# A change to a kernel

A Trainium2 kernel in raw Bass for eight cores. Each change is traced through the code before it is run; then its result is given, and at the end why.

## The inputs

From the reference program:

~~~python
D_MODEL = 1024
BATCH = 4
SEQ = 4096
DEPTH = 1
D_PLE = 256
D_MIX = 2 * D_MODEL
D_SSM = D_MIX // 2
D_CONF = D_MIX - D_SSM
SSM_HEAD_DIM = 64
SSM_HEADS = D_SSM // SSM_HEAD_DIM
SSM_GROUPS = 2
SSM_HPG = SSM_HEADS // SSM_GROUPS
SSM_STATE = 128
SSM_CONV_K = 4
CHUNK = 128
CONF_K = 31
LN_EPS = 1e-5
RMS_EPS = 1e-5
COLS = (D_SSM,
        D_SSM,
        SSM_GROUPS * SSM_STATE,
        SSM_GROUPS * SSM_STATE,
        SSM_HEADS,
        2 * D_CONF,
        D_CONF)
D_IN_PROJ = sum(COLS)
SPLITS = tuple(int(s) for s in np.cumsum(COLS)[:-1])
DEEPNORM_ALPHA = (2.0 * DEPTH) ** 0.25
DEEPNORM_BETA = (8.0 * DEPTH) ** -0.25
def setup_inputs(seed: int = 0) -> dict:
    key = jax.random.key(seed)
    ks = jax.random.split(key, 26)
    nrm = jax.random.normal
    f32 = jnp.float32
    x = nrm(ks[0], (BATCH, SEQ, D_MODEL), f32)
    p = nrm(ks[1], (DEPTH, BATCH, SEQ, D_PLE), f32)
    ln_emb_g = 1.0 + 0.02 * nrm(ks[2], (D_MODEL,), f32)
    ln_emb_b = 0.02 * nrm(ks[3], (D_MODEL,), f32)
    w_in = nrm(ks[4], (DEPTH, D_MODEL, D_IN_PROJ), f32) * D_MODEL ** -0.5
    d_xbc = D_SSM + 2 * SSM_GROUPS * SSM_STATE
    ssm_conv_w = nrm(ks[5], (DEPTH, SSM_CONV_K, d_xbc), f32) * SSM_CONV_K ** -0.5
    ssm_conv_b = 0.02 * nrm(ks[6], (DEPTH, d_xbc), f32)
    dt0 = jnp.exp(jax.random.uniform(ks[7], (DEPTH, SSM_HEADS), f32, np.log(1e-3), np.log(1e-1)))
    dt_bias = dt0 + jnp.log(-jnp.expm1(-dt0))
    a_log = jnp.log(jax.random.uniform(ks[8], (DEPTH, SSM_HEADS), f32, 1.0, 16.0))
    d_skip = 1.0 + 0.1 * nrm(ks[9], (DEPTH, SSM_HEADS), f32)
    ssm_norm_g = 1.0 + 0.02 * nrm(ks[10], (DEPTH, D_SSM), f32)
    b_glu = 0.02 * nrm(ks[11], (DEPTH, 2 * D_CONF), f32)
    conf_conv_w = nrm(ks[12], (DEPTH, CONF_K, D_CONF), f32) * CONF_K ** -0.5
    conf_conv_b = 0.02 * nrm(ks[13], (DEPTH, D_CONF), f32)
    conf_ln_g = 1.0 + 0.02 * nrm(ks[14], (DEPTH, D_CONF), f32)
    conf_ln_b = 0.02 * nrm(ks[15], (DEPTH, D_CONF), f32)
    w_out = nrm(ks[16], (DEPTH, D_MIX, D_MODEL), f32) * (DEEPNORM_BETA * (2.0 / (D_MIX + D_MODEL)) ** 0.5)
    b_out = 0.02 * nrm(ks[17], (DEPTH, D_MODEL), f32)
    ln1_g = 1.0 + 0.02 * nrm(ks[18], (DEPTH, D_MODEL), f32)
    ln1_b = 0.02 * nrm(ks[19], (DEPTH, D_MODEL), f32)
    w_ple_gate = nrm(ks[20], (DEPTH, D_MODEL, D_MODEL), f32) * D_MODEL ** -0.5
    w_ple_proj = nrm(ks[21], (DEPTH, D_PLE, D_MODEL), f32) * (DEEPNORM_BETA * (2.0 / (D_PLE + D_MODEL)) ** 0.5)
    ln2_g = 1.0 + 0.02 * nrm(ks[22], (DEPTH, D_MODEL), f32)
    ln2_b = 0.02 * nrm(ks[23], (DEPTH, D_MODEL), f32)
    return {"x": x, "p": p, "ln_emb_g": ln_emb_g, "ln_emb_b": ln_emb_b, "w_in": w_in,
            "ssm_conv_w": ssm_conv_w, "ssm_conv_b": ssm_conv_b, "dt_bias": dt_bias,
            "a_log": a_log, "d_skip": d_skip, "ssm_norm_g": ssm_norm_g, "b_glu": b_glu,
            "conf_conv_w": conf_conv_w, "conf_conv_b": conf_conv_b, "conf_ln_g": conf_ln_g,
            "conf_ln_b": conf_ln_b, "w_out": w_out, "b_out": b_out, "ln1_g": ln1_g,
            "ln1_b": ln1_b, "w_ple_gate": w_ple_gate, "w_ple_proj": w_ple_proj,
            "ln2_g": ln2_g, "ln2_b": ln2_b}
~~~

## The kernel

This version passes the check below. Parts that the changes do not touch are left out, as marked.

~~~python
import numpy as np
from contextlib import ExitStack
import concourse.bass as bass
import concourse.mybir as mybir
from concourse.bass_utils import run_bass_kernel_spmd
F32 = mybir.dt.float32
BF16 = mybir.dt.bfloat16
I32 = mybir.dt.int32
AF = mybir.ActivationFunctionType
ALU = mybir.AluOpType
D_MODEL = 1024
SEQ = 4096
# ... lines 13 to 33 left out
def seed_rsqrt(e, ve, y, n):
    return e.tensor_scalar(out=y[:, 0:n].bitcast(I32), in0=ve[:, 0:n].bitcast(I32), scalar1=-0.5, scalar2=MAGIC, op0=ALU.mult,
                           op1=ALU.add)
def newton(e, tk, ve, y, tb, n):
    for it in range(2):
# ... lines 39 to 42 left out
        tk.mark(e.tensor_scalar(out=tb[:, 0:n], in0=tb[:, 0:n], scalar1=-0.5, scalar2=1.5, op0=ALU.mult, op1=ALU.add))
# ... lines 44 to 49 left out
def newton_stt(e, tk, ve, y, tb, n):
    for it in range(2):
# ... lines 52 to 55 left out
        last = e.scalar_tensor_tensor(out=y[:, 0:n], in0=tb[:, 0:n], scalar=1.5, in1=y[:, 0:n], op0=ALU.add, op1=ALU.mult)
# ... lines 57 to 79 left out
def phase_ssd(nc, g):
# ... lines 81 to 135 left out
    def N(name):
        return newsem(nc, sems, "A_" + name)
    const_ld, xin_ld = N("const_ld"), [N(f"xin_ld{j}") for j in range(6)]
    wx_ld, wb_ld, wc_ld, wdt_ld, wz_ld = [N(f"wx_ld{j}") for j in range(4)], N("wb_ld"), N("wc_ld"), N("wdt_ld"), N("wz_ld")
    ident, konst, dg4, dDk, rk, abc_ok, dh_ok = N("ident"), N("konst"), N("dg4"), N("dDk"), N("rk"), N("abc_ok"), N("dh_ok")
    st_ok, rs_ok, xn_ok, lnT, hT_ok, hal_cp = N("st_ok"), N("rs_ok"), N("xn_ok"), N("lnT"), N("hT_ok"), N("hal_cp")
    pj, raw_ok, conv, xc_ok, zd, gz_ok = N("pj"), N("raw_ok"), N("conv"), N("xc_ok"), N("zd"), N("gz_ok")
    dtr, v_ok, e_ok, adt_ok, cum, exi_ok, ex_ok = N("dtr"), N("v_ok"), N("e_ok"), N("adt_ok"), N("cum"), N("exi_ok"), N("ex_ok")
    dec_ok, wpre_ok, chl, chl_ok = N("dec_ok"), N("wpre_ok"), N("chl"), N("chl_ok")
    t3_ok, t3_st, L_ld, R_ld = N("t3_ok"), N("t3_st"), N("L_ld"), [N("R_ld0"), N("R_ld1")]
    xT, bT, xdt_ok, xdd_ok, btm_ok, cbm_ok = N("xT"), N("bT"), N("xdt_ok"), N("xdd_ok"), N("btm_ok"), N("cbm_ok")
    seg, lq_ok, mt_ok, yoff, yo_ev, yd, yt_ok = N("seg"), N("lq_ok"), N("mt_ok"), N("yoff"), N("yo_ev"), N("yd"), N("yt_ok")
    snew, sdec, sadd, sbf_ok = N("snew"), N("sdec"), N("sadd"), N("sbf_ok")
    ytg, ss_ok, rms_ok, yn_ok, ynT, ys_ok, ys_st = N("ytg"), N("ss_ok"), N("rms_ok"), N("yn_ok"), N("ynT"), N("ys_ok"), [N("ys_st0"), N("ys_st1")]
    yn_last = N("yn_last")
    gb, ga, hb, sg_ok, s1_ok, u_ok, u_st = N("gb"), N("ga"), N("hb"), N("sg_ok"), N("s1_ok"), N("u_ok"), [N("u_st0"), N("u_st1")]
    sgh_ok, uh_ok, uh_st = N("sgh_ok"), N("uh_ok"), [N("uh_st0"), N("uh_st1")]
    tkd, tkp, tka = Tick(N("dve_chain")), Tick(N("pool_chain")), Tick(N("act_chain"))
# ... lines 154 to 246 left out
    def pool(e):
# ... lines 248 to 257 left out
        e.tensor_copy(out=g.identb[:, :], in_=g.identf[:, :]).then_inc(ident, 1)
# ... lines 259 to 312 left out
        e.tensor_scalar(out=NEGM[:, :, :], in0=U[:, :].unsqueeze(1).to_broadcast([128, 4, 128]), scalar1=30000.0, scalar2=-30000.0,
                        op0=ALU.mult, op1=ALU.add).then_inc(rk, 1)
# ... lines 315 to 330 left out
        for s in range(5, 9):
            if s == 5:
# ... lines 333 to 336 left out
                tkp.mark(e.tensor_tensor(out=d32, in0=g.identf[:, 0:32], in1=g.identf[:, 32:64], op=ALU.add))
                tkp.wait(e)
                tkp.mark(e.tensor_tensor(out=d32, in0=d32, in1=g.identf[:, 64:96], op=ALU.add))
                tkp.wait(e)
                tkp.mark(e.tensor_tensor(out=d32, in0=d32, in1=g.identf[:, 96:128], op=ALU.add))
# ... lines 342 to 346 left out
            for h in range(2):
# ... lines 348 to 385 left out
                tkp.mark(e.tensor_scalar(out=rve[:, :], in0=ss[pr % 2][:, :], scalar1=1.0 / 512.0, scalar2=RMS_EPS,
                                         op0=ALU.mult, op1=ALU.add))
# ... lines 388 to 403 left out
    def dve(e):
# ... lines 405 to 414 left out
        def hT_evac(r):
# ... lines 416 to 423 left out
            for k in range(8):
                ins = e.tensor_scalar(out=g.hT[:, q % 4, k, (r % 2) * 256:(r % 2) * 256 + 256].rearrange("p (a t) -> p a t", a=2),
                                      in0=src[:, :, k, :], scalar1=g.g0fm[:, k:k + 1], scalar2=g.b0fm[:, k:k + 1],
                                      op0=ALU.mult, op1=ALU.add)
            ins.then_inc(hT_ok, 1)
        def raw_ev(n):
# ... lines 430 to 438 left out
            elif m < 10 or q > 4:
# ... lines 440 to 449 left out
        def soft_a(src, n, c0):
            k = n // 16
            tkd.wait(e)
            tkd.mark(e.tensor_tensor(out=v3(v_[:, 0:n], k), in0=v3(src, k), in1=dtb[:, :].unsqueeze(1).to_broadcast([128, k, 16]),
                                     op=ALU.add))
# ... lines 455 to 458 left out
        def soft_b1(n):
# ... lines 460 to 467 left out
            tkd.mark(e.tensor_scalar(out=p_[:, 0:n], in0=w_[:, 0:n], scalar1=1.0 / 11.0, scalar2=1.0 / 9.0,
                                     op0=ALU.mult, op1=ALU.add))
# ... lines 470 to 478 left out
        def soft_b4(dst, n):
# ... lines 480 to 484 left out
            tkd.mark(e.scalar_tensor_tensor(out=dst[:, 0:n], in0=p_[:, 0:n], scalar=2.0, in1=v_[:, 0:n], op0=ALU.mult,
                                            op1=ALU.add))
# ... lines 487 to 516 left out
        def xdd_pre(c):
# ... lines 518 to 520 left out
            e.tensor_tensor(out=v3(xdd[c % 2][:, :]), in0=v3(g.psb(2)[:, :]), in1=bc(wpre[:, c * 16:(c + 1) * 16], 64),
                            op=ALU.mult).then_inc(xdd_ok, 1)
        def xdt_ev(c):
# ... lines 524 to 529 left out
            e.tensor_tensor(out=v3(xdt[c % 2][:, :]), in0=v3(g.psb(2)[:, :]),
                            in1=bc(dtq[q % 2][:, (c % 4) * 16:(c % 4) * 16 + 16], 64), op=ALU.mult).then_inc(xdt_ok, 1)
        def bcb_ev(c):
# ... lines 533 to 537 left out
            tkd.mark(e.tensor_copy(out=B_tm[c % 2][:, :], in_=g.psb(3)[:, 0:256]))
# ... lines 539 to 563 left out
        def yd_add(c):
            mi = c - 16
            for gg in range(2):
# ... lines 567 to 569 left out
                e.tensor_tensor(out=yt[c % 2][:, sl], in0=yt[c % 2][:, sl], in1=g.PS[6 + gg][:, :],
                                op=ALU.add).then_inc(yt_ok, 1)
        def s_add(c):
            mi = c - 16
            e.wait_ge(sdec, mi + 1)
            for gg in range(2):
                e.wait_ge(snew, 32 + 2 * mi + gg + 1)
                sl = slice(gg * 512, (gg + 1) * 512)
                e.tensor_tensor(out=S[:, sl], in0=S[:, sl], in1=g.PS[4 + gg][:, :], op=ALU.add).then_inc(sadd, 1)
        def glu(i):
# ... lines 580 to 589 left out
            e.scalar_tensor_tensor(out=u_fm[i % 2], in0=g.PS[1][:, :].rearrange("p (t f) -> p f t", f=4), scalar=g.bga[:, i:i + 1],
                                   in1=sgA.rearrange("p (t f) -> p f t", f=4), op0=ALU.add, op1=ALU.mult).then_inc(u_ok, 1)
        def halo_glu(i):
# ... lines 593 to 597 left out
            tkd.mark(e.scalar_tensor_tensor(out=sgh, in0=g.PS[3][:, 416:448], scalar=g.bga[:, i:i + 1], in1=sgh, op0=ALU.add,
# ... lines 599 to 615 left out
        for n in range(NB):
# ... lines 617 to 633 left out
            if n == 17:
# ... lines 635 to 637 left out
                for d in (1, 2, 4, 8):
                    tkd.wait(e)
                    ins = e.tensor_tensor(out=p_[:, 0:256 - 16 * d], in0=p_[:, 0:256 - 16 * d], in1=p_[:, 16 * d:256], op=ALU.add)
# ... lines 641 to 733 left out
        tkd.mark(e.tensor_scalar(out=rve[:, :], in0=ss[1][:, :], scalar1=1.0 / 512.0, scalar2=RMS_EPS, op0=ALU.mult, op1=ALU.add))
# ... lines 735 to 746 left out
    def act(e):
# ... lines 748 to 784 left out
        def btm(c):
# ... lines 786 to 788 left out
            e.activation(out=B_tm[c % 2][:, :], in_=g.psb(3)[:, 0:256], func=AF.Copy).then_inc(btm_ok, 1)
# ... lines 790 to 798 left out
        def sbf(mi):
# ... lines 800 to 802 left out
            e.activation(out=Sbf[:, :], in_=S[:, :], func=AF.Copy).then_inc(sbf_ok, 1)
# ... lines 804 to 814 left out
        def ys_ev(c):
# ... lines 816 to 819 left out
            e.activation(out=ysT[c % 2][:, :, :], in_=g.psb(2)[:, :].rearrange("p (a b) -> p a b", a=8),
                         func=AF.Copy).then_inc(ys_ok, 1)
# ... lines 822 to 929 left out
        for gg in range(2):
            ins = e.activation(out=yn[0][:, gg * 512:(gg + 1) * 512], in_=yt[0][:, gg * 512:(gg + 1) * 512], func=AF.Copy,
# ... lines 932 to 936 left out
    def pe(e):
        cnt = {"z": 0}
        def ln_T(r):
# ... lines 940 to 942 left out
            for a in range(2):
                for k in range(8):
                    ins = e.transpose(out=g.psb(4 + a)[:, k * 128:(k + 1) * 128], in_=xn[r % 2][:, a, k * 128:(k + 1) * 128],
                                      identity=g.identb[:, :])
# ... lines 947 to 999 left out
        def x_T(c):
            q, j = c // 4, c % 4
            for ct in range(8):
                ins = e.transpose(out=g.psb(2)[:, ct * 128:(ct + 1) * 128], in_=XC(q)[:, ct, j * 128:(j + 1) * 128],
                                  identity=g.identb[:, :])
            ins.then_inc(xT, 1)
        def b_T(c):
            q, j = c // 4, c % 4
            for b in range(2):
                ins = e.transpose(out=g.psb(3)[:, b * 128:(b + 1) * 128], in_=XC(q)[:, 8 + b, j * 128:(j + 1) * 128],
                                  identity=g.identb[:, :])
# ... lines 1011 to 1036 left out
        def segm(c, qq):
# ... lines 1038 to 1049 left out
            e.matmul(g.PS[4 + n % 2][:, :], lhsT=g.identb[:, :], rhs=NEGM[:, :, :].rearrange("p a b -> p (a b)"), start=True,
# ... lines 1051 to 1092 left out
        def yn_T(c):
# ... lines 1094 to 1101 left out
            for ct in range(8):
                ins = e.transpose(out=g.psb(2)[:, ct * 128:(ct + 1) * 128], in_=yn[c % 2][:, ct * 128:(ct + 1) * 128],
                                  identity=g.identb[:, :])
# ... lines 1105 to 1224 left out
                    if h == 0:
                        dt_raw(s)
                    else:
                        cums(s)
                segm(c1, 2)
                segm(c1, 3)
                if c0 >= 18:
                    yn_T(c0 - 1)
                if P:
                    convo(b)
                y_off(c0)
                if P:
                    z_unit(s, *zo[0])
                    convo(b + 1)
                y_diag(c0)
                if P:
                    z_unit(s, *zo[1])
                    convo(b + 2)
                if s == 8:
                    glu(3 * h + 1)
                if c0 < 31:
                    s_new(c0)
                if s == 8:
                    glu(3 * h + 2)
                if P:
                    proj(b + 3)
                    cnt["raw"] = b + 4
                    z_unit(s, *zo[2])
                    convo(b + 3)
                y_off(c1)
                if P:
                    proj(b + 4)
                    cnt["raw"] = b + 5
                y_diag(c1)
                if P:
                    convo(b + 4)
                    z_unit(s, *zo[3])
                if c1 < 31:
                    s_new(c1)
                if P:
                    proj(b + 5)
                    cnt["raw"] = b + 6
                    convo(b + 5)
        glu(6)
        glu(7)
        yn_T(30)
        yn_T(31)
    with nc.Block() as block:
        block.sync(sp)
        block.gpsimd(pool)
        block.vector(dve)
        block.scalar(act)
        block.tensor(pe)
    end_phase(nc, sems)
    st.close()
def phase_conf(nc, g):
    st = ExitStack()
    sems = []
    Wb, Wa = g.W1, g.W2
    Wcg = sb(nc, st, "Wcg", [128, 8, 1024], BF16)
    W31 = sb(nc, st, "W31", [128, 32, 8, 32, 4], BF16)
    W0 = sb(nc, st, "W0", [128, 32, 32, 2], BF16)
    ut = g.ut
    cvo = sb(nc, st, "cvo", [128, 4, 1024], F32)
    nn = [sb(nc, st, f"nn{j}", [128, 1024], F32) for j in range(2)]
    u_fm = [sb(nc, st, f"u_fm{j}", [128, 4, 128], BF16) for j in range(2)]
    sg = g.xq[:, :, :].rearrange("p a b -> p (a b)")[:, 4352:5376].bitcast(F32)
    gy = [sb(nc, st, f"gy{j}", [128, 1024], BF16) for j in range(2)]
    CB, CG, CL = (sb(nc, st, n, [128, 1024], F32) for n in ("CB", "CG", "CL"))
    bga, bgb = g.bga, g.bgb
    bst = [sb(nc, st, f"bstB{j}", [128, 2, 6], F32) for j in range(4)]
    mv = sb(nc, st, "mvB", [128, 4, 2], F32)
    ve, tb = sb(nc, st, "veB", [128, 4], F32), sb(nc, st, "tbB", [128, 4], F32)
    lr, ln = sb(nc, st, "lrB", [128, 4], F32), sb(nc, st, "lnB", [128, 4], F32)
    def N(name):
        return newsem(nc, sems, "B_" + name)
    cb_ld, bc_ld = N("cb_ld"), N("bc_ld")
    wg_ld = [N(f"wg_ld{j}") for j in range(2)]
    w31_d = N("w31_d")
    gb, ga, sg_ok, u_ok, u_st = N("gb"), N("ga"), N("sg_ok"), N("u_ok"), [N("u_st0"), N("u_st1")]
# ... lines 1305 to 1310 stand in the diff
    def sp(e):
        def store_u(qq, i):
            P = 8 * (qq - 1) + i
            e.wait_ge(u_ok, P + 1)
            e.dma_start(out=g.U_d[:, i * 128:(i + 1) * 128, 8 + 128 * qq:136 + 128 * qq].rearrange("f c t -> c f t"),
                        in_=u_fm[P % 2][:, :, :]).then_inc(u_st[P % 2], 16)
        def load_u(qq, h):
            for j in range(2):
                e.wait_ge(u_st[j], 16 * (4 * (qq - 1) + 2 * h + 2))
            e.wait_ge(cv, 8 * (qq - 1) + 4 * h + 4)
            for f in range(4):
                e.dma_start(out=ut[f * 32:(f + 1) * 32, 16 * h:16 * h + 16, :],
                            in_=g.U_d[f, h * 512:(h + 1) * 512, 128 * qq:128 * qq + 136].rearrange("(b c) t -> c b t", c=32)
                            ).then_inc(ut_ld[h], 16)
        e.dma_start(out=CB[:, :], in_=g.cbbc_d[:, :]).then_inc(cb_ld, 16)
        for q in range(3):
            for i in range(4):
                store_u(q + 1, i)
                if q == 0 and i == 0:
                    for t_, d_ in ((CG, g.cgbc_d), (CL, g.clbc_d)):
                        e.dma_start(out=t_[:, :], in_=d_[:, :]).then_inc(bc_ld, 16)
            load_u(q + 1, 0)
            for i in range(4, 8):
                store_u(q + 1, i)
            load_u(q + 1, 1)
    def w31_part(e, blk):
        e.tensor_tensor(out=W31[:, blk, :, :, :],
                        in0=g.taps[:, blk, 4:36].rearrange("p (j s) -> p j s", s=4).unsqueeze(2).to_broadcast([128, 8, 32, 4]),
                        in1=g.d32x[:, :, :].unsqueeze(1).to_broadcast([128, 8, 32, 4]), op=ALU.mult).then_inc(w31_d, 1)
    def pool(e):
        e.wait_ge(cv, 1)
        for j in range(2):
            e.dma_start(out=Wcg[:, :, j * 512:(j + 1) * 512],
                        in_=g.w_in[:, 4624 + j * 512:5136 + j * 512].rearrange("(k p) n -> p k n", p=128)).then_inc(wg_ld[j], 16)
        e.wait_ge(bc_ld, 32)
        def beta(n):
            x = nn[n % 2]
            e.wait_ge(ng_ok, n + 1)
            e.tensor_tensor(out=x[:, :], in0=x[:, :], in1=CL[:, :], op=ALU.add).then_inc(nb_ok, 1)
        for q in range(4):
            if q == 3:
                e.wait_ge(gb, 24)
                e.wait_ge(ga, 24)
# ... lines 1354 to 1367 stand in the diff
            e.wait_ge(sg_ok, P + 1)
            if P > 0:
                e.wait_ge(u_ok, P)
            tkd.mark(e.tensor_scalar_add(out=sg[:, :], in0=g.PS[2 * (P % 2)][:, :], scalar1=1.0))
            tkd.wait(e)
            e.wait_ge(ga, P + 1)
            if P >= 2:
                e.wait_ge(u_st[P % 2], 16 * (P // 2))
            e.scalar_tensor_tensor(out=u_fm[P % 2][:, :, :], in0=g.PS[2 * (P % 2) + 1][:, :].rearrange("p (t f) -> p f t", f=4),
                                   scalar=bga[:, i:i + 1], in1=sg[:, :].rearrange("p (t f) -> p f t", f=4), op0=ALU.add,
                                   op1=ALU.mult).then_inc(u_ok, 1)
        def conv_ev(q, gI):
            G = 8 * q + gI
            e.wait_ge(cv, G + 1)
            if q > 0 and gI == 0:
                e.wait_ge(nr_ok, 4 * q)
            e.tensor_tensor(out=cvo[:, :, gI * 128:(gI + 1) * 128].rearrange("p s (b c) -> p b s c", c=32),
                            in0=g.PS[4 + G % 2][:, :].rearrange("p (b c s) -> p b s c", b=4, s=4),
                            in1=CB[:, gI * 128:(gI + 1) * 128].rearrange("p (b c) -> p b c", c=32).unsqueeze(2).to_broadcast([128, 4, 4, 32]),
                            op=ALU.add).then_inc(cv_ok, 1)
        def half_stats(q, psi, c):
            e.wait_ge(cv_ok, 8 * q + 4 * c + 4)
            if q > 0:
                e.wait_ge(rs_ok, q)
            tkd.mark(e.bn_stats(out=bst[psi][:, c, :], in_=cvo[:, 3 - psi, c * 512:(c + 1) * 512]))
        def conv_stats(q, gI):
            conv_ev(q, gI)
            if gI >= 4:
                half_stats(q, gI - 4, 0)
        def stats(q):
            for psi in range(4):
                half_stats(q, psi, 1)
            tkd.wait(e)
            for psi in range(4):
                tkd.mark(e.bn_aggr(out=mv[:, psi, :], in_=bst[psi][:, :, :]))
            tkd.wait(e)
            if q > 0:
                e.wait_ge(nr_ok, 4 * q)
            tkd.mark(e.tensor_scalar_add(out=ve[:, :], in0=mv[:, :, 1], scalar1=LN_EPS))
            tkd.wait(e)
            tkd.mark(seed_rsqrt(e, ve, lr, 4))
            tkd.wait(e)
            tkd.mark(newton_stt(e, tkd, ve, lr, tb, 4))
            tkd.wait(e)
            e.scalar_tensor_tensor(out=ln[:, :], in0=mv[:, :, 0], scalar=-1.0, in1=lr[:, :], op0=ALU.mult,
                                   op1=ALU.mult).then_inc(rs_ok, 1)
# ... lines 1414 to 1419 stand in the diff
                        in1=g.d32x[:, :, 0:2].unsqueeze(1).to_broadcast([128, 32, 32, 2]), op=ALU.mult).then_inc(w31_d, 1)
        def part(gI):
            for blk in range(4 * gI, 4 * gI + 4):
                w31_part(e, blk)
        part(0)
        for i in range(4):
            glu(1, i)
            for gI in (2 * i, 2 * i + 1):
                if gI < 7:
                    part(gI + 1)
                if gI == 0:
                    e.wait_ge(cb_ld, 16)
                conv_stats(0, gI)
        for q in range(4):
            if q > 0:
                for i in range(4):
                    conv_stats(q, 2 * i)
                    if q < 3:
# ... lines 1438 to 1455 stand in the diff
            e.wait_ge(gb, P + 1)
            e.activation(out=g.PS[2 * (P % 2)][:, :], in_=g.PS[2 * (P % 2)][:, :], func=AF.Tanh, bias=bgb[:, i:i + 1],
                         scale=0.5).then_inc(sg_ok, 1)
# ... lines 1459 to 1465 stand in the diff
        def silu_g(n, h):
            e.wait_ge(gt, 2 * n + h + 1)
            if n >= 2 and h == 0:
# ... lines 1469 to 1475 stand in the diff
            e.wait_ge(yT, n + 1)
            e.activation(out=tokens(q, psi), in_=g.psb(7)[:, :].rearrange("p (a b) -> p a b", a=8), func=AF.Copy).then_inc(yc_ok, 1)
        for q in range(4):
            for i in range(4):
                if q < 3:
# ... lines 1481 to 1498 stand in the diff
            if first and P >= 2:
                e.wait_ge(u_ok, P - 1)
            for k in range(8):
                ins = e.matmul(g.PS[bank][:, :], lhsT=W[:, k, i * 128:(i + 1) * 128], rhs=g.hT[:, qq, k, :], start=(k == 0), stop=(k == 7))
            ins.then_inc(sem, 1)
        def glu_b(qq, i):
            half(qq, i, Wb, 2 * (i % 2), True, gb)
        def glu_a(qq, i):
            half(qq, i, Wa, 2 * (i % 2) + 1, False, ga)
        def conv(q, gI):
            G = 8 * q + gI
            if gI % 4 == 0:
                e.wait_ge(ut_ld[gI // 4], 64 * (q + 1))
            if G >= 2:
                e.wait_ge(cv_ok, G - 1)
            if q == 0:
                e.wait_ge(w31_d, 4 * gI + 5)
            for b in range(4):
                blk = 4 * gI + b
                o = b * 128
                for j in range(8, 0, -1):
                    e.matmul(g.PS[4 + G % 2][:, o:o + 128], lhsT=ut[:, blk, j:j + 128],
                             rhs=W31[:, blk, j - 1, :, :].rearrange("p a b -> p (a b)"), start=(j == 8), stop=False)
                ins = e.matmul(g.PS[4 + G % 2][:, o:o + 128].rearrange("p (c s) -> p c s", s=4)[:, :, 2:4], lhsT=ut[:, blk, 0:128],
                               rhs=W0[:, blk, :, :].rearrange("p a b -> p (a b)"), start=False, stop=True)
            ins.then_inc(cv, 1)
        def gate(n, h):
            q, psi = n // 4, n % 4
            if n == 0:
                e.wait_ge(wg_ld[h], 16)
            if 2 * n + h >= 1:
                e.wait_ge(g_ok, 2 * n + h)
            x = tokens(q, psi)
            for k in range(8):
# ... lines 1533 to 1539 stand in the diff
                ins = e.transpose(out=g.psb(7)[:, k * 128:(k + 1) * 128], in_=gy[n % 2][:, k * 128:(k + 1) * 128], identity=g.identb[:, :])
            ins.then_inc(yT, 1)
        for q in range(4):
            for i in range(4):
                if q > 0:
                    conv(q, 2 * i)
                if q < 3:
                    glu_b(q + 1, i)
                    glu_a(q + 1, i)
                if q == 0:
                    conv(q, 2 * i)
                if q > 0 and i == 0:
                    y_T(4 * q - 1)
                conv(q, 2 * i + 1)
            for i in range(4):
                n = 4 * q + i
                if q < 3:
                    glu_b(q + 1, 4 + i)
                gate(n, 0)
# ... lines 1559 to 1566 stand in the diff
        block.gpsimd(pool)
        block.vector(dve)
        block.scalar(act)
        block.tensor(pe)
    end_phase(nc, sems)
    st.close()
def phase_out(nc, g):
    NP = NCH // 2
    st = ExitStack()
    sems = []
    Wo = [W[:, :, :].rearrange("p a b -> p (a b)").rearrange("p (k n) -> p k n", k=16) for W in (g.W1, g.W2)]
    Wg = [sb(nc, st, f"Wg{j}", [128, 8, 512], BF16) for j in range(2)]
    Wp = sb(nc, st, "Wp", [128, 2, 1024], BF16)
    G0, G1, B1, G2, B2 = (sb(nc, st, n, [128, 1024], F32) for n in ("G0", "G1", "B1", "G2", "B2"))
    B0rows = sb(nc, st, "B0rows", [33, 1024], BF16)
    ngfm = sb(nc, st, "ngfm", [128, 8], F32)
    pT = sb(nc, st, "pT", [128, 2, NM], BF16)
    ys = [sb(nc, st, f"ys{j}", [128, 8, 256], BF16) for j in range(2)]
    xr = [sb(nc, st, f"xr{j}", [128, 1024], F32) for j in range(6)]
    h1 = [sb(nc, st, f"h1{j}", [128, 1024], F32) for j in range(6)]
    h1b = [sb(nc, st, f"h1b{j}", [128, 1024], BF16) for j in range(2)]
    h1T = [sb(nc, st, f"h1T{j}", [128, 8, 128], BF16) for j in range(2)]
    sg = [sb(nc, st, f"sgC{j}", [128, 512], F32) for j in range(2)]
    bst = [sb(nc, st, f"bstC{j}", [128, 2, 6], F32) for j in range(2)]
    def lnset(n):
        return {"mv": [sb(nc, st, f"{n}mv{j}", [128, 2, 2], F32) for j in range(2)],
                "tb": sb(nc, st, n + "tb", [128, 2], F32),
                "nm": sb(nc, st, n + "nm", [128, 2], F32),
                "r": [sb(nc, st, f"{n}r{j}", [128, 2], F32) for j in range(2)],
                "n": [sb(nc, st, f"{n}n{j}", [128, 2], F32) for j in range(2)]}
    l1, l2 = lnset("l1"), lnset("l2")
    f1, f2, hf = h1[0], h1[1], h1[2]
    def N(name):
        return newsem(nc, sems, "C_" + name)
    const_ld, row_ld, g0_ld, x_ld, ys_ld = N("const_ld"), N("row_ld"), N("g0_ld"), [N(f"x_ld{j}") for j in range(6)], [N("ys_ld0"), N("ys_ld1")]
    wo_ld, wg_ld, wp_ld, p_ld = g.wo_ld, [N(f"wg_ld{j}") for j in range(2)], N("wp_ld"), N("p_ld")
    kon_p, kon_d, wsc = N("kon_p"), N("kon_d"), N("wsc")
    t0_ok, g0_ok, op, r_ok = N("t0_ok"), N("g0_ok"), N("op"), N("r_ok")
    rs1, n1_ok, g1_ok, b1_ok, hb_ok, hT, h1_ok = N("rs1"), N("n1_ok"), N("g1_ok"), N("b1_ok"), N("hb_ok"), N("hT"), N("h1_ok")
    gt, pl, sg_ok, ra, rb = N("gt"), N("pl"), N("sg_ok"), N("ra"), N("rb")
    rs2, o_ok, og, ob, out_st = N("rs2"), N("o_ok"), N("og"), N("ob"), [N(f"out_st{j}") for j in range(6)]
    g1_d, b1_d, og_d, ob_d = N("g1_d"), N("b1_d"), N("og_d"), N("ob_d")
    tkd = Tick(N("dve_chain"))
    def sp(e):
        def load_x(m):
            if m >= 6:
                e.wait_ge(n1_ok, m - 5)
            e.dma_start(out=xr[m % 6][:, :], in_=g.xa[NM + m * 128:NM + (m + 1) * 128, :]).then_inc(x_ld[m % 6], 16)
        def load_ys(t):
            if t >= 2:
                e.wait_ge(op, 4 * (t - 1))
            e.dma_start(out=ys[t % 2][:, :, :], in_=g.YS_d[:, :, t * 256:(t + 1) * 256]).then_inc(ys_ld[t % 2], 16)
        def store(m):
            if m < NCH - 1:
                e.wait_ge(ob, m + 1)
            else:
                e.wait_ge(ob_d, 1)
            e.dma_start(out=g.out_d[m * 128:(m + 1) * 128, :], in_=h1[m % 6][:, :]).then_inc(out_st[m % 6], 16)
        for t_, d_ in ((f1[0:33, :], g.b0row_d), (f2[0:33, :], g.boutrow_d), (ngfm[:, :], g.ngfm_d)):
            e.dma_start(out=t_, in_=d_[:, :]).then_inc(row_ld, 16)
        load_ys(0)
        e.dma_start(out=G0[:, :], in_=g.g0bc_d[:, :]).then_inc(g0_ld, 16)
        for m in range(4):
            load_x(m)
        for t_, d_ in ((G1, g.g1bc_d), (B1, g.b1bc_d), (G2, g.g2bc_d), (B2, g.b2bc_d)):
            e.dma_start(out=t_[:, :], in_=d_[:, :]).then_inc(const_ld, 16)
        load_ys(1)
        for t in range(2, NP):
            load_x(2 * t)
            load_x(2 * t + 1)
            load_ys(t)
            if t >= 4:
                store(2 * t - 8)
                store(2 * t - 7)
        for m in range(2 * NP - 8, 2 * NP):
            store(m)
        for j in range(6):
            e.wait_ge(out_st[j], 16 * len(range(j, NCH, 6)))
    def pool(e):
        e.memset(g.ones33[:, :], 1.0).then_inc(kon_p, 1)
# ... lines 1647 to 1658 left out
        def scale_out(m):
# ... lines 1660 to 1663 left out
            e.tensor_tensor(out=o[:, :], in0=o[:, :], in1=B2[:, :], op=ALU.add).then_inc(ob, 1)
        def affine1(m):
# ... lines 1666 to 1669 left out
            e.tensor_tensor(out=x[:, :], in0=x[:, :], in1=B1[:, :], op=ALU.add).then_inc(b1_ok, 1)
# ... lines 1671 to 1685 left out
    def dve(e):
# ... lines 1687 to 1692 left out
        def chain(s, t, normed, done, bank):
# ... lines 1694 to 1702 left out
            for it in range(2):
# ... lines 1704 to 1710 left out
                tkd.mark(e.scalar_tensor_tensor(out=y if it == 0 else yp, in0=tb, scalar=1.5, in1=yp, op0=ALU.add, op1=ALU.mult))
# ... lines 1712 to 1714 left out
        def r_add(m, nb):
# ... lines 1716 to 1718 left out
            e.tensor_tensor(out=xr[m % 6][:, sl], in0=xr[m % 6][:, sl], in1=g.PS[(2 * m + nb) % 3][:, :], op=ALU.add).then_inc(r_ok, 1)
# ... lines 1720 to 1722 left out
        def hT_ev(m):
# ... lines 1724 to 1726 left out
            e.tensor_copy(out=h1T[m % 2][:, :, :], in_=g.psb(3)[:, :].rearrange("p (a b) -> p a b", a=8)).then_inc(h1_ok, 1)
# ... lines 1728 to 1731 left out
        def r2b(m):
            for nb in range(2):
# ... lines 1734 to 1737 left out
                e.scalar_tensor_tensor(out=h1[m % 6][:, sl], in0=h1[m % 6][:, sl], scalar=ALPHA, in1=g.PS[6 + nb][:, :], op0=ALU.mult,
                                       op1=ALU.add).then_inc(rb, 1)
            e.wait_ge(rb, 2 * m + 2)
            stats(h1[m % 6], l2, m)
        def affine(m, count, first, a, b, sem_a, sem_b):
# ... lines 1743 to 1746 left out
            e.tensor_tensor(out=x[:, :], in0=x[:, :], in1=b[:, :], op=ALU.add).then_inc(sem_b, 1)
        e.wait_ge(row_ld, 48)
        e.wait_ge(kon_p, 2)
        tkd.mark(e.scalar_tensor_tensor(out=f1[0:33, :], in0=f1[0:33, :], scalar=ALPHA, in1=f2[0:33, :], op0=ALU.mult, op1=ALU.add))
# ... lines 1751 to 1790 left out
    def act(e):
# ... lines 1792 to 1805 left out
        def hb(m):
            if m < NCH - 2:
                e.wait_ge(b1_ok, m + 1)
            elif m == NCH - 2:
# ... lines 1810 to 1814 left out
            e.activation(out=h1b[m % 2][:, :], in_=h1[m % 6][:, :], func=AF.Copy).then_inc(hb_ok, 1)
# ... lines 1816 to 1846 left out
    def pe(e):
# ... lines 1848 to 1868 left out
        def h_T(m):
# ... lines 1870 to 1874 left out
            for k in range(8):
                ins = e.transpose(out=g.psb(3)[:, k * 128:(k + 1) * 128], in_=h1b[m % 2][:, k * 128:(k + 1) * 128], identity=g.identb[:, :])
# ... lines 1877 to 1924 left out
def build():
# ... lines 1926 to 1951 left out
    with ExitStack() as st:
# ... lines 1953 to 1955 left out
        def psb(i):
            return g.PSt[:, i, :].bitcast(BF16)
        g.psb = psb
        R = "right"
        g.identf = sb(nc, st, "identf", [128, 128], F32, R)
        g.identb = sb(nc, st, "identb", [128, 128], BF16, R)
# ... lines 1962 to 2052 left out
~~~

## The check

Each version is built for the chip and then run in the instruction-level simulator with its race detector on. The run must end, and the outputs must be finite and agree with the reference within bounds. A version can fail by a data race, a semaphore race, a deadlock, NaN or inf, wrong values, a read of memory that it has not written, or a refusal by the build. The simulator fills memory that was never written with NaN and refuses most reads of bytes that still belong to an earlier tile. The race detector takes semaphore waits and drains, with what follows from them, as order. Queue order serves between TensorE's matmuls and transposes, except in the row-tile case below; on another engine it does not order a compute instruction's write after an earlier compute instruction's read, whatever the distance. It also counts as data races, when nothing orders them, two engines on one PSUM bank and 32-partition quadrant, reads included; two matmuls from different row tiles of one tiling mode into one bank and quadrant; and two Pool instructions in which different Q7 cores both read or both write the same 16 partitions, the cores being counted from each operand's start partition. A wait on an engine's compute instruction covers its earlier compute instructions. Most reads of SBUF or PSUM bytes last written under another tensor's name are refused, padding included.

## Change 1, to the kernel above

~~~diff
--- before.py
+++ after.py
@@ -1305,6 +1305,7 @@
     ut_ld, cv, cv_ok, rs_ok, nr_ok = g.ut_ld, N("cv"), N("cv_ok"), N("rs_ok"), N("nr_ok")
     ng_ok, nb_ok, ns_ok, y_ok, yT, yc_ok = N("ng_ok"), N("nb_ok"), N("ns_ok"), N("y_ok"), N("yT"), N("yc_ok")
     gt, g_ok = N("gt"), N("g_ok")
+    lb_ok, ly_ok = N("lb_ok"), N("ly_ok")
     tkd, tkp, tka = Tick(N("dve_chain")), Tick(N("pool_chain")), Tick(N("act_chain"))
     def tokens(q, psi):
         return g.hT[:, q, :, :].rearrange("p k (t f) -> p k f t", f=4)[:, :, psi, :]
@@ -1354,14 +1355,12 @@
                 for j, W in enumerate((g.W1, g.W2)):
                     e.dma_start(out=W[:, :, :].rearrange("p a b -> p (a b)").rearrange("p (k n) -> p k n", k=16),
                                 in_=g.w_out[:, j * 512:(j + 1) * 512].rearrange("(k p) n -> p k n", p=128)).then_inc(g.wo_ld[j], 16)
-            beta(4 * q)
-            for psi in range(4):
-                n = 4 * q + psi
-                e.wait_ge(ns_ok, n + 1)
-                e.wait_ge(g_ok, 2 * n + 2)
-                e.tensor_tensor(out=gy[n % 2][:, :], in0=gy[n % 2][:, :], in1=nn[n % 2][:, :], op=ALU.mult).then_inc(y_ok, 1)
-                if psi < 3:
-                    beta(n + 1)
+            else:
+                for n in range(4 * q, 4 * q + 4):
+                    beta(n)
+                    e.wait_ge(ns_ok, n + 1)
+                    e.wait_ge(g_ok, 2 * n + 2)
+                    e.tensor_tensor(out=gy[n % 2][:, :], in0=gy[n % 2][:, :], in1=nn[n % 2][:, :], op=ALU.mult).then_inc(y_ok, 1)
     def dve(e):
         def glu(qq, i):
             P = 8 * (qq - 1) + i
@@ -1414,6 +1413,18 @@
         def gam(n):
             e.wait_ge(nr_ok, n + 1)
             e.tensor_tensor(out=nn[n % 2][:, :], in0=nn[n % 2][:, :], in1=CG[:, :], op=ALU.mult).then_inc(ng_ok, 1)
+        def last_beta(n):
+            x = nn[n % 2]
+            e.wait_ge(ng_ok, n + 1)
+            e.tensor_tensor(out=x[:, :], in0=x[:, :], in1=CL[:, :], op=ALU.add).then_inc(lb_ok, 1)
+        def last_mult(n):
+            e.wait_ge(ns_ok, n + 1)
+            e.wait_ge(g_ok, 2 * n + 2)
+            e.tensor_tensor(out=gy[n % 2][:, :], in0=gy[n % 2][:, :], in1=nn[n % 2][:, :], op=ALU.mult).then_inc(ly_ok, 1)
+        def yc_ev(n, k0, k1):
+            e.wait_ge(yT, n + 1)
+            e.tensor_copy(out=tokens(3, n % 4)[:, k0:k1, :], in_=g.psb(7)[:, k0 * 128:k1 * 128].rearrange("p (a b) -> p a b", a=k1 - k0)
+                          ).then_inc(yc_ok, 1)
         e.wait_ge(g.d32_ok, 1)
         e.wait_ge(g.tap_ld, 48)
         e.tensor_tensor(out=W0[:, :, :, :], in0=g.taps[:, :, 2:4].unsqueeze(2).to_broadcast([128, 32, 32, 2]),
@@ -1438,18 +1449,26 @@
                         glu(q + 1, i)
                     conv_stats(q, 2 * i + 1)
             stats(q)
-            for i in range(4):
-                n = 4 * q + i
-                if q < 3:
+            if q < 3:
+                for i in range(4):
+                    n = 4 * q + i
+                    if n == 0:
+                        e.wait_ge(bc_ld, 32)
+                    gam(n)
                     glu(q + 1, 4 + i)
-                if n == 0:
-                    e.wait_ge(bc_ld, 32)
-                gam(n)
-                if q == 3 and i > 0:
-                    e.wait_ge(yT, n)
-                    e.tensor_copy(out=tokens(q, i - 1), in_=g.psb(7)[:, :].rearrange("p (a b) -> p a b", a=8)).then_inc(yc_ok, 1)
-        e.wait_ge(yT, 16)
-        e.tensor_copy(out=tokens(3, 3), in_=g.psb(7)[:, :].rearrange("p (a b) -> p a b", a=8)).then_inc(yc_ok, 1)
+        for n in (12, 13):
+            gam(n)
+            last_beta(n)
+        last_mult(12)
+        gam(14)
+        last_beta(14)
+        last_mult(13)
+        gam(15)
+        last_beta(15)
+        last_mult(14)
+        last_mult(15)
+        yc_ev(14, 0, 8)
+        yc_ev(15, 0, 4)
     def act(e):
         def sig_b(qq, i):
             P = 8 * (qq - 1) + i
@@ -1459,7 +1478,9 @@
         def norm(n):
             q, psi = n // 4, n % 4
             e.wait_ge(rs_ok, q + 1)
-            if n >= 2:
+            if n >= 14:
+                e.wait_ge(ly_ok, n - 13)
+            elif n >= 2:
                 e.wait_ge(y_ok, n - 1)
             e.activation(out=nn[n % 2][:, :], in_=cvo[:, 3 - psi, :], func=AF.Identity, bias=ln[:, psi:psi + 1],
                          scale=lr[:, psi:psi + 1]).then_inc(nr_ok, 1)
@@ -1469,7 +1490,10 @@
                 e.wait_ge(yT, n - 1)
             e.activation(out=gy[n % 2][:, h * 512:(h + 1) * 512], in_=g.PS[6][:, :], func=AF.Silu).then_inc(g_ok, 1)
         def silu_n(n):
-            e.wait_ge(nb_ok, n + 1)
+            if n < 12:
+                e.wait_ge(nb_ok, n + 1)
+            else:
+                e.wait_ge(lb_ok, n - 11)
             e.activation(out=nn[n % 2][:, :], in_=nn[n % 2][:, :], func=AF.Silu).then_inc(ns_ok, 1)
         def yc_ev(n):
             q, psi = n // 4, n % 4
@@ -1481,18 +1505,36 @@
                     sig_b(q + 1, i)
                 if q > 0 and i == 0:
                     yc_ev(4 * q - 1)
-            for i in range(4):
-                n = 4 * q + i
-                if q < 3:
+            if q < 3:
+                for i in range(4):
+                    n = 4 * q + i
                     sig_b(q + 1, 4 + i)
-                silu_g(n, 0)
-                if i > 0:
-                    silu_n(n - 1)
-                silu_g(n, 1)
-                norm(n)
-                if i > 0 and q < 3:
-                    yc_ev(n - 1)
-            silu_n(4 * q + 3)
+                    if i > 0:
+                        silu_n(n - 1)
+                    silu_g(n, 0)
+                    norm(n)
+                    silu_g(n, 1)
+                    if i > 0:
+                        yc_ev(n - 1)
+                silu_n(4 * q + 3)
+        for n in (12, 13):
+            silu_g(n, 0)
+            silu_g(n, 1)
+            norm(n)
+        silu_n(12)
+        norm(14)
+        silu_n(13)
+        silu_g(14, 0)
+        silu_g(14, 1)
+        norm(15)
+        silu_n(14)
+        yc_ev(12)
+        silu_g(15, 0)
+        silu_g(15, 1)
+        silu_n(15)
+        yc_ev(13)
+        e.wait_ge(yT, 16)
+        e.activation(out=tokens(3, 3)[:, 4:8, :], in_=g.psb(7)[:, 512:1024].rearrange("p (a b) -> p a b", a=4), func=AF.Copy)
     def pe(e):
         def half(qq, i, W, bank, first, sem):
             P = 8 * (qq - 1) + i
@@ -1533,7 +1575,10 @@
                 ins = e.matmul(g.PS[6][:, :], lhsT=x[:, k, :], rhs=Wcg[:, k, h * 512:(h + 1) * 512], start=(k == 0), stop=(k == 7))
             ins.then_inc(gt, 1)
         def y_T(n):
-            e.wait_ge(y_ok, n + 1)
+            if n < 12:
+                e.wait_ge(y_ok, n + 1)
+            else:
+                e.wait_ge(ly_ok, n - 11)
             if n > 0:
                 e.wait_ge(yc_ok, n)
             for k in range(8):
@@ -1559,8 +1604,11 @@
                 if q < 3:
                     glu_a(q + 1, 4 + i)
                 gate(n, 1)
-                if i > 0:
+                if q < 3 and i > 0:
                     y_T(n - 1)
+                if q == 3 and i > 1:
+                    y_T(n - 2)
+        y_T(14)
         y_T(15)
     with nc.Block() as block:
         block.sync(sp)
~~~

### Trace

**Step 1. The hunks in order.**
- Hunk 1 adds the semaphores `lb_ok` and `ly_ok`.
- Hunk 2 (Pool): at q = 3 only the `w_out` loads remain. For q < 3 each n runs `beta(n)`, then the `gy` product. Touches `nn`, `gy`, `nb_ok`, `y_ok`.
- Hunk 3 (Vector): adds `last_beta` (`nn`, `lb_ok`), `last_mult` (`gy`, `ly_ok`) and `yc_ev` (bank 7 to `tokens(3, ·)`, `yc_ok`).
- Hunk 4 (Vector): for q < 3 `gam(n)` now stands before `glu(q + 1, 4 + i)`. After the loop comes a straight tail for n = 12..15.
- Hunk 5 (Scalar): `norm(n)` waits on `ly_ok` from n = 14.
- Hunk 6 (Scalar): `silu_n(n)` waits on `lb_ok` from n = 12.
- Hunk 7 (Scalar): new order for q < 3, and a straight tail for 12..15. The second half of `tokens(3, 3)` is evacuated here without an increment.
- Hunk 8 (Tensor): `y_T(n)` waits on `ly_ok` from n = 12.
- Hunk 9 (Tensor): at q = 3 `y_T(n - 2)` follows `gate(n, 1)` for i > 1. `y_T(14)` and `y_T(15)` come last.

**Step 2. New counts.** `ly_ok` gets one increment per `last_mult`, in the order 12, 13, 14, 15. `norm(14)` waits for 1 and `norm(15)` for 2, which are the products that last read `nn[0]` and `nn[1]`. `norm(12)` waits `y_ok >= 11` and `norm(13)` waits `y_ok >= 12`; Pool produces exactly 12 (n = 0..11). `lb_ok` rises for 12, 13, 14, 15, and `silu_n(n)` waits for n − 11. `y_T(12)` waits `ly_ok >= 1` and `y_T(15)` waits for 4. The counts agree.

**Step 3. Pool, q < 3: does `beta(n)` after the product of n − 1 close a cycle?** Take n = 5 (q = 1, i = 1).
- Scalar runs `sig_b(2, 5)`, `silu_n(4)`, `silu_g(5, 0)`, `norm(5)`, `silu_g(5, 1)`, `yc_ev(4)`.
- `silu_n(4)` needs `nb_ok >= 5`, which is `beta(4)`. That needs `ng_ok >= 5`, so `gam(4)`, so `norm(4)`, which ran in the previous trip. Pool reaches `beta(4)` after the product of 3, whose `silu_n(3)` closed the previous q.
- `norm(5)` needs `y_ok >= 4`, the same product of 3.
- `silu_g(5, 0)` needs `yT >= 4`, which is `y_T(3)`; Tensor issued it in the conv loop of q = 1.
- `yc_ev(4)` needs `y_T(4)`. Tensor issues it after `gate(5, 1)`, which waits for `g_ok >= 11`, given by `silu_g(5, 0)` earlier in this trip.

No cycle for this trip.

**Step 4. Vector, q < 3: can `gam(n)` in front of `glu` starve Tensor?** At n = 5, `gam(5)` waits for `norm(5)`, behind `sig_b(2, 5)` and `silu_g(5, 0)`. These need `glu_b(2, 5)` (P = 13, waiting `u_ok >= 12`) and `gate(5, 0)`. `u_ok` 12 comes from `glu` with P = 11, already done by then. `glu_a(2, 5)` follows `gate(5, 0)` and does not need `glu` of P = 13. At the first trip, n = 0, there is no `y_ok` or `yT` wait. At n = 11 the arithmetic is the same, and `silu_n(11)` closes q = 2, so the product of 11 brings `y_ok` to 12. The early phases run through.

**Step 5. Entering q = 3.** Tensor runs `conv(3, 0)`, `y_T(11)` (`y_ok >= 12`, `yc_ok >= 11`), then the other convs. After `y_T(11)`, `yT` = 12. Scalar runs `yc_ev(11)`, so `yc_ok` = 12. Pool waits `gb` and `ga` at 24, both reached in q = 2, and issues its loads.

**Step 6. The tail on Tensor against the tail on Scalar.** Tensor's loop at q = 3 expands to:
`gate(12,0) gate(12,1) gate(13,0) gate(13,1) gate(14,0) gate(14,1) y_T(12) gate(15,0) gate(15,1) y_T(13) y_T(14) y_T(15)`.

The waits are:
- `gate(n, h)`: `e.wait_ge(g_ok, 2 * n + h)`.
- `silu_g(n, h)`: `e.wait_ge(gt, 2 * n + h + 1)`, and under `if n >= 2 and h == 0:` also `e.wait_ge(yT, n - 1)`.

Scalar by hand:
- `silu_g(12, 0)` needs `gt >= 25` and `yT >= 11`: met. `silu_g(12, 1)` and `norm(12)` go; `g_ok` = 26.
- `silu_g(13, 0)` needs `yT >= 12`: met by `y_T(11)`. Then `silu_g(13, 1)`, with `g_ok` = 28, and `norm(13)`.
- Vector runs `gam(12)`, `last_beta(12)`, `gam(13)`, `last_beta(13)`. `silu_n(12)` makes `ns_ok` 13, and `last_mult(12)` sets `ly_ok` = 1.
- `norm(14)` goes, then `silu_n(13)` with `lb_ok >= 2`.
- `silu_g(14, 0)` needs `gt >= 29`, given by `gate(14, 0)` (which waited for `g_ok >= 28`), and `yT >= 13`.

The question is who brings `yT` to 13. Only `y_T` increments it, once per call, and the thirteenth call is `y_T(12)`. On Tensor that call stands after `gate(14, 1)`, which waits for `g_ok >= 29`. The 29th increment of `g_ok` is `silu_g(14, 0)` itself.

So `gate(14, 1)` waits for `silu_g(14, 0)`, and `silu_g(14, 0)` waits for `y_T(12)`, queued behind `gate(14, 1)`.

**Step 7. Is there a way out of the cycle?** `y_T` has other calls only for n ≤ 11 and n ≥ 13. `g_ok` is incremented only in `silu_g`, and the tail issues no other `silu_g` before `silu_g(14, 0)`. The Trainium skill's TensorE page lets the queue pull LDWEIGHTS ahead but keeps MATMULs in program order; a transpose is a MATMUL, so `y_T(12)` cannot pass the stalled gate. The removed arrangement had `y_T(n - 1)` at i = 1, placing `y_T(12)` before `gate(14, 0)`; the delay by one trip makes the cycle. Vector meanwhile passes `gam(14)`, `last_beta(14)` and `last_mult(13)` and stops at `gam(15)`, waiting for `norm(15)` behind the blocked `silu_g`.

**Step 8. The remaining places.**
- The final evacuation: Vector's `yc_ev(15, 0, 4)` and Scalar's copy of columns 512:1024 both wait only for `yT` = 16, and both read bank 7 on all quadrants. `psb(7)` is 1024 bf16, 2 KiB, one bank. The Trainium skill's PSUM page counts reads by two engines at different columns of one bank and quadrant as a collision. Nothing orders the two reads, so this is a second fault, beyond the point where the run stops.
- The `yc_ok` sequence is 13 and 14 from Scalar, 15 and 16 from Vector. `y_T(14)` waits for 14 and `y_T(15)` for 15, so those increments are chained through `yT`.
- `tokens(3, 2)` is written after `y_T(14)`, which lies after `gate(14, 1)` on Tensor, so the old tokens have been read.
- The new Vector operands are SBUF tensors or a bf16 read of PSUM into SBUF; these are legal.

**Step 9. Weighing.** The cycle of step 6 holds on every schedule: it consists of fixed semaphore counts and queue order. The bank 7 collision needs `yT` = 16, never reached, as `yT` stays at 12. The forecast is that the run hangs in the conformer phase, with Tensor at `gate(14, 1)` on `g_ok >= 29` and Scalar at `silu_g(14, 0)` on `yT >= 13`.

Verdict before the run: it deadlocks (chance of passing: 2 in 100).

### Result

The version deadlocked.

~~~text
DeadlockException: Deadlock detected!
simulate(): machine quiescent with 5 timeline(s) still parked — deadlock:
  Core 0: ACT waits for PE, PE waits for ACT.
  Core 0: ACT is stuck at I-9119 (EventSemaphore, just before kernel.py:1491): B_yT (Sem129) is 12 and must be >= 13. PE I-11146 (Matmult, kernel.py:1585) would add 1, but comes 18 instructions after I-11128, where PE is stuck; 3 more instructions would add to it.
  Core 0: PE is stuck at I-11128 (EventSemaphore, just before kernel.py:1575): B_g_ok (Sem132) is 28 and must be >= 29. ACT I-9120 (Activation, kernel.py:1491) would add 1, but comes 1 instruction after I-9119, where ACT is stuck; 3 more instructions would add to it.
  Core 0: PL is stuck at I-11209 (EventSemaphore, just before kernel.py:67): barrier_Pool_Activation_PE_DVE_SP_gather (Sem96) is 1 and must be >= 4. ACT I-11200 (Drain, just after kernel.py:1537) would add 1, but comes 23 instructions after I-9119, where ACT is stuck; 10 more instructions would add to it.
  Core 0: DVE is stuck at I-8891 (EventSemaphore, just before kernel.py:1415): B_nr_ok (Sem124) is 15 and must be >= 16. ACT I-9125 (Activation, kernel.py:1485) would add 1, but comes 6 instructions after I-9119, where ACT is stuck.
  Core 0: SP is stuck at I-11207 (EventSemaphore, just after kernel.py:1323): barrier_Pool_Activation_PE_DVE_SP_release (Sem97) is 0 and must be >= 1. PL I-11210 (EventSemaphore, just before kernel.py:67) would add 4, but comes 1 instruction after I-11209, where PL is stuck; 2 more instructions would add to it.
~~~

## Trying a fix

Step 6 found this cycle: ACT is parked before `silu_g(14, 0)` with `B_yT` 12 of 13, and PE before `gate(14, 1)` with `B_g_ok` 28 of 29. `y_T(12)` must precede that gate. Step 8's unordered bank 7 reads, which the hang hides, are mended too.

~~~diff
--- before.py
+++ after.py
@@ -1534,5 +1534,5 @@
         silu_n(15)
         yc_ev(13)
-        e.wait_ge(yT, 16)
+        e.wait_ge(yc_ok, 16)
         e.activation(out=tokens(3, 3)[:, 4:8, :], in_=g.psb(7)[:, 512:1024].rearrange("p (a b) -> p a b", a=4), func=AF.Copy)
     def pe(e):
@@ -1604,9 +1604,9 @@
                 if q < 3:
                     glu_a(q + 1, 4 + i)
+                if q == 3 and i > 1:
+                    y_T(n - 2)
                 gate(n, 1)
                 if q < 3 and i > 0:
                     y_T(n - 1)
-                if q == 3 and i > 1:
-                    y_T(n - 2)
         y_T(14)
         y_T(15)
~~~

`y_T(12)` needs `ly_ok` 1 and `yc_ok` 12, both given before `silu_g(14, 0)`; `y_T(13)` needs `ly_ok` 2 and `yc_ok` 13, both given before `silu_g(15, 0)`. So `yT` reaches 13 and 14 in time. The final Scalar copy now follows Vector's sixteenth `yc_ok`, which itself follows `yT` 16, so the bank 7 reads are ordered. The remaining risk is a race that the hang hid in the tail or in a left-out part. Chance of passing: 88 in 100.

The patched version passed the check.

The run confirms that both hunks together let the phase end without deadlock or race, though not on a chip; neither hunk was tested alone. The patch cures the hang, and the wait on `yc_ok` orders the two reads of bank 7. It gives up the overlap of Vector's and Scalar's halves of the last evacuation. The second hunk also moves `y_T(13)` before `gate(15, 1)`, where an equal cycle stood.

## Why change 1 failed

The rule that decides is in the code's counts: a wait cannot be met when its supplier is queued behind a wait that needs the first one's result. The TensorE page adds that MATMULs keep program order. Before change 1, `y_T(n - 1)` already ran at i = 1, ahead of the gates of the next trip.

Step 8's second fault falls under the PSUM page's rule that two engines may not access one bank and quadrant at once, reads included. A chip would hang too, since fixed counts close the cycle on every schedule.

The trace in hindsight. The forecast was right. Step 6 decided it, and step 7 closed the ways out; its stop for Vector at `gam(15)` is confirmed by `B_nr_ok` 15 against 16. Step 7's claim that the tail issues no other `silu_g` before `silu_g(14, 0)` is false as written: the tail issues the four of n = 12 and 13 first. The conclusion stands, since step 6 had already counted them in the 28.

The first run settles that Tensor and Scalar stay parked and that `yT` stays at 12. It never reached the second fault in step 8, the two engines reading bank 7 after `yT` = 16. The patched version orders those reads, so no run shows that fault by itself. The trace did not name the like cycle at `gate(15, 1)`, where `g_ok` must reach 31 while `silu_g(15, 0)` waits for `yT` 14. No deciding step rested on left-out lines.

To carry over. When a producer call is moved later on an in-order queue, recount each wait now ahead of it and follow who supplies that count: if the supplier itself waits for the moved call, the two engines lock.
